# A change to a kernel

A Trainium2 kernel in Tile. Each change is traced through the code before it is run; then its result is given, and at the end why.

## The inputs

From the reference program:

~~~python
D_MODEL = 1024
BATCH = 1
SEQ = 256
DEPTH = 1
CHUNK = 64
PLE_DIM = 256
GLA_HEADS = 4
GLA_DK = 128
GLA_DV = 256
GLA_GATE_RANK = 16
GLA_GATE_TAU = 16.0
GLA_QK = GLA_HEADS * GLA_DK
GLA_V = GLA_HEADS * GLA_DV
ATT_HEADS = 16
ATT_DH = 64
ATT_W = ATT_HEADS * ATT_DH
ATT_PAST_CHUNKS = 8
REL_CLIP = 256
N_EXPERTS = 32
TOP_K = 4
D_EXPERT = D_MODEL
SWIGLU_ALPHA = 1.702
SWIGLU_LIMIT = 7.0
EPS = 1e-6
IN_SPLITS = (GLA_QK, GLA_QK, GLA_V, GLA_GATE_RANK, GLA_V, ATT_W, ATT_W, ATT_W, D_MODEL, D_MODEL)
D_IN = 2 * GLA_QK + 2 * GLA_V + GLA_GATE_RANK + 3 * ATT_W + 2 * D_MODEL
kernel_name = 'hybrid_gla_bandattn_moe_ple_block'
_drawn_inputs = setup_inputs
def setup_inputs(seed: int = 0) -> dict:
    key = jax.random.key(seed)
    ks = jax.random.split(key, 20)
    def nrm(k, shape, scale):
        return jax.random.normal(k, shape, jnp.float32) * scale
    def gain(k, shape):
        return 1.0 + nrm(k, shape, 0.05)
    D, E, F = D_MODEL, N_EXPERTS, D_EXPERT
    return {
        'x': nrm(ks[0], (BATCH, SEQ, D), 1.0),
        'p': nrm(ks[1], (DEPTH, BATCH, SEQ, PLE_DIM), 1.0),
        'ln_mix': gain(ks[2], (DEPTH, D)),
        'w_in': nrm(ks[3], (DEPTH, D, D_IN), D ** -0.5),
        'w_gk': nrm(ks[4], (DEPTH, GLA_GATE_RANK, GLA_QK), GLA_GATE_RANK ** -0.5),
        'b_gk': nrm(ks[5], (DEPTH, GLA_QK), 0.1),
        'gla_norm': gain(ks[6], (DEPTH, GLA_DV)),
        'rel_bias': nrm(ks[7], (DEPTH, ATT_HEADS, 2 * REL_CLIP + 1), 0.1),
        'w_out': nrm(ks[8], (DEPTH, D, D), D ** -0.5),
        'ln_moe': gain(ks[9], (DEPTH, D)),
        'w_router': nrm(ks[10], (DEPTH, D, E), D ** -0.5),
        'b_router': nrm(ks[11], (DEPTH, E), 0.01),
        'w1': nrm(ks[12], (DEPTH, E, D, 2 * F), D ** -0.5),
        'b1': nrm(ks[13], (DEPTH, E, 2 * F), 0.01),
        'w2': nrm(ks[14], (DEPTH, E, F, D), F ** -0.5),
        'b2': nrm(ks[15], (DEPTH, E, D), 0.01),
        'ln_ple': gain(ks[16], (DEPTH, D)),
        'w_ple_gate': nrm(ks[17], (DEPTH, D, D), D ** -0.5),
        'w_ple_proj': nrm(ks[18], (DEPTH, PLE_DIM, D), PLE_DIM ** -0.5),
        'ln_final': gain(ks[19], (D,)),
    }
def setup_inputs(seed=0):
    import zlib
    import numpy as np
    out = dict(_drawn_inputs(seed))
    spreads = {}
    factors = {'b1': 8.0, 'b2': 8.0, 'ln_ple': 6.96}
    for name, (base, spread) in spreads.items():
        noise = np.random.default_rng([zlib.crc32(name.encode()), seed]).standard_normal(out[name].shape)
        drawn = base * np.exp(spread * noise) if base else spread * noise
        out[name] = __import__('jax').numpy.asarray(drawn.astype(out[name].dtype))
    for name, factor in factors.items():
        out[name] = (out[name] * factor).astype(out[name].dtype)
    return out
~~~

## The kernel

This version passes the check below. Parts that the changes do not touch are left out, as marked.

~~~python
import itertools
from contextlib import ExitStack
import concourse.bass as bass
import concourse.tile as tile
from concourse import mybir
from concourse._compat import with_exitstack
F32 = mybir.dt.float32
F32R = mybir.dt.float32r
I32 = mybir.dt.int32
U32 = mybir.dt.uint32
AF = mybir.ActivationFunctionType
ALU = mybir.AluOpType
AX = mybir.AxisListType
PSUM = bass.MemoryType.PSUM
P = 128
D = 1024
KC = D // P
T = 256
NE = 32
CAP = 64
H_G = 4
H_A = 16
EPS = 1e-6
LIM = 7.0
ALPHA = 1.702
# ... lines 26 to 33 stand in the diff
def const_blob():
    import numpy as np
    c = np.zeros((P, C_N), np.float32)
    i = np.arange(P)
# ... lines 38 to 44 left out
    for n, L in enumerate(SMALL):
# ... lines 46 to 52 left out
def block_kernel(ctx: ExitStack, tc: tile.TileContext, x, p, ln_mix, w_in, w_gk, b_gk, gla_norm, rel_rev,
                 w_out, ln_moe, w_router, b_router, w1, b1, w2, b2, ln_ple, w_ple_gate, w_ple_proj,
                 ln_final, consts, out, dbg=None):
    nc = tc.nc
    dbg = dbg or {}
# ... lines 58 to 64 stand in the diff
    cb = cn.tile([P, C_U], F32, name="cb")
    ident = cb[:, C_ID:C_ID + P]
    eps = cb[:, C_EPS:C_EPS + 1]
# ... lines 68 to 70 left out
    Z = cb[:, C_Z:C_Z + 64].rearrange("p (h e) -> p h e", h=2)
    BH = cn.tile([P, D], F32R, name="BH")
    lnT = cn.tile([P, 24], F32, name="lnT")
    gates = cn.tile([P, 2, NE], F32, name="gates")
    posm = cn.tile([P, 2, NE], F32, name="posm")
    cnti = cn.tile([P, 1], I32, name="cnti")
    lg = cn.tile([P, 2, NE], F32, name="lg")
    sel = cn.tile([P, 2, NE], F32, name="sel")
    m8 = cn.tile([P, 2, 8], F32, name="m8")
    r1 = [cn.tile([P, 1], F32, name=f"r1_{tb}") for tb in range(2)]
    def rstd(ss, width, pool, nm, r=None):
        r = r if r is not None else pool.tile(list(ss.shape), F32, name=nm)
        nc.scalar.activation(r, ss, AF.Sqrt, bias=eps, scale=1.0 / width)
        nc.vector.reciprocal(r, r)
        return r
    def rev(a):
# ... lines 87 to 92 stand in the diff
    with ExitStack() as px:
        wk = px.enter_context(tc.tile_pool(name="wk", bufs=1))
        ps = px.enter_context(tc.tile_pool(name="ps", bufs=1, space=PSUM))
        def pa(nm):
            return ps.tile([P, 512], F32, name=nm, tag="a", bufs=4)
        def pp(nm):
            return ps.tile([P, 2, 512], F32, name=nm, tag="pp", bufs=2)
        def split(hi, lo, full):
            return nc.scalar.copy(hi, full), nc.vector.tensor_tensor(lo, full, hi.bitcast(F32), op=ALU.subtract)
        def kept(tag, bufs=1):
            wk.tile([P, 1], F32, name="place", tag=tag, bufs=bufs)
        va0 = wk.tile([P, 2, 512], F32, name="va0", tag="hh")
        jk0 = [wk.tile([P, D], F32, name="jk00", tag="hl")]
        xl = wk.tile([P, KC, T], F32R, name="xl", tag="xl")
        kept("tB1")
        warm = wk.tile([P, 1], F32, name="warm", tag="hf")
        ssg = wk.tile([P, 8], F32, name="ssg")
        ss1 = [wk.tile([P, 3], F32, name=f"ss1_{tb}") for tb in range(2)]
        top = wk.tile([P, 2, 8], F32, name="top")
# ... lines 112 to 118 stand in the diff
        wgs = wk.tile([P, KC, 32], F32R, name="wgs")
        gka = wk.tile([33, T], F32, name="gka")
        tB = [wk.tile([P, 4, T], F32, name=f"tB{gr}", tag=f"tB{gr}") for gr in range(2)]
        lnm = wk.tile([P, 512], F32, name="lnm", tag="xf", bufs=2)[0:8, 0:P]
        qk0 = wk.tile([P, 2, 4, T], F32, name="qk0", tag="hA")
        xh = wk.tile([P, KC, T], F32R, name="xh")
        jk0.append(wk.tile([P, D], F32, name="jk01", tag="sg"))
        cm = wk.tile([P, C_N - C_U], F32, name="cm")
        wgk = wk.tile([P, KC, 16], F32, name="wgk")
# ... lines 128 to 135 left out
        xfs = [wk.tile([P, 2, T], F32, name="xf", tag=t, bufs=n)
               for t, n in (("vg", 1), ("hf", 1), ("xf", 2), ("sg", 1))]
        nc.sync.dma_start(x_sb[:, 0, :], xv[:, 0, :])
        nc.scalar.dma_start(cb[:, 0:C_LS], consts[:, 0:C_LS])
        nc.scalar.dma_start(lnm, ln_mix.rearrange("o (k p) -> (o k) p", p=P))
        nc.scalar.dma_start(wgk, w_in[0, :, 2048:2064].rearrange("(k p) c -> p k c", p=P))
# ... lines 142 to 149 stand in the diff
        nc.gpsimd.dma_start(cm, consts[:, C_U:C_N])
# ... lines 151 to 157 stand in the diff
            nc.vector.tensor_tensor_reduce(jk0[0], x_sb[:, 0, :], x_sb[:, 0, :], 1.0, 0.0, op0=ALU.mult,
                                           op1=ALU.add, accum_out=ss0[:, 0:1])
            nc.scalar.activation(jk0[1][:, 0:512], x_sb[:, 1, 0:512], AF.Square, accum_out=ss0[:, 1:2])
            nc.vector.tensor_tensor_reduce(jk0[1][:, 512:D], x_sb[:, 1, 512:D], x_sb[:, 1, 512:D], 1.0, ss0[:, 1:2],
                                           op0=ALU.mult, op1=ALU.add, accum_out=ss0[:, 2:3])
            ts = [pa("t_x").rearrange("p (b t) -> p b t", b=2) for k2 in range(4)]
            tpp = pp("t_r0")
            t0, tr0 = tpp[:, 1, :], tpp[:, 0, :]
            for tb in range(2):
                for k in range(KC):
                    nc.tensor.transpose(ts[k // 2][:, k % 2, tb * P:tb * P + P], x_sb[:, tb, k * P:k * P + P], ident)
            tc.keep_in_program_order(nc.tensor.transpose(t0[:, 0:8], lnm, ident[0:8, 0:8]))
            r0 = rstd(ss0[:, 0:3:2], D, wk, "r0")
            tc.keep_in_program_order(nc.vector.tensor_copy(lnT[:, 0:8], t0[:, 0:8]))
            for tb in range(2):
                nc.tensor.matmul(tr0[:, tb * P:tb * P + P], r0[:, tb:tb + 1].to_broadcast([P, P]), ident,
                                 start=tb == 0, stop=True, skip_group_check=True)
            nc.vector.tensor_copy(rbc, tr0[:, 0:T])
        def normed(k2):
            xf, ks = xfs[k2], slice(2 * k2, 2 * k2 + 2)
            for j in range(2):
                k = 2 * k2 + j
                nc.vector.scalar_tensor_tensor(xf[:, j, :], ts[k2][:, j, :], lnT[:, k:k + 1], rbc,
                                               op0=ALU.mult, op1=ALU.mult)
            nc.scalar.copy(xh[:, ks, :], xf)
            return lambda: nc.vector.tensor_tensor(xl[:, ks, :], xf, xh[:, ks, :].bitcast(F32), op=ALU.subtract)
        def unit_steps(col0, transposed, nm, done, before=None):
# ... lines 185 to 192 stand in the diff
                    k = half * 4 + kk
                    if kk % 2 == 0:
                        wh = wk.tile([P, 2, 512], F32R, name="wh", tag="wh", bufs=4)
                        wl = wk.tile([P, 2, 512], F32R, name="wl", tag="wl", bufs=4)
                        if before is None:
                            with tc.high_priority(offset=150):
                                split(wh, wl, raw[:, kk:kk + 2, :])
                        else:
                            nc.scalar.copy(wh, raw[:, kk:kk + 2, :])
                            then = before(k // 2)
                            nc.vector.tensor_tensor(wl, raw[:, kk:kk + 2, :], wh.bitcast(F32), op=ALU.subtract)
                            then()
                    for pi, (wt, xt) in enumerate(((wh, xh), (wl, xh), (wh, xl))):
                        first = k == 0 and pi == 0
                        last = k == KC - 1 and pi == 2
                        if before is not None:
                            for c in range(8 * (kk % 2)):
                                nc.tensor.matmul(av[:, c % 4, :], wt[:, c // 4, c % 4 * P:c % 4 * P + P],
                                                 xt[:, k - 1 + c // 4, :], start=k == 1 and pi == 0 and c in (0, 2),
                                                 stop=last, skip_group_check=True)
                        elif transposed:
                            for c in range(4):
                                nc.tensor.matmul(av[:, c, :], wt[:, kk % 2, c * P:c * P + P], xt[:, k, :],
                                                 start=first and c % 2 == 0, stop=last, skip_group_check=True)
                        elif half == 0 or kk < 2:
                            for tb in range(2):
                                nc.tensor.matmul(av[:, tb, :], xt[:, k, tb * P:tb * P + P], wt[:, kk % 2, :],
                                                 start=first, stop=last)
                    ws.append((wh, wl))
                    if transposed and k == KC - 1:
                        done(av)
                    if transposed or half == 0 or kk < 2:
                        yield
                if half and not transposed:
                    for tb in range(2):
                        for kk in range(2, 4):
                            wh, wl = ws[4 + kk]
                            for pi, (wt, xt) in enumerate(((wh, xh), (wh, xl), (wl, xh))):
                                nc.tensor.matmul(av[:, tb, :], xt[:, 4 + kk, tb * P:tb * P + P], wt[:, kk % 2, :],
                                                 start=False, stop=kk == 3 and pi == 2)
# ... lines 233 to 237 left out
            for step in unit_steps(*args[:3], r.append, *args[3:]):
                pass
            return r[0]
# ... lines 241 to 248 stand in the diff
            def q_done(av):
                nc.scalar.mul(rev(qaT), av.rearrange("p c (b t) -> p (c b) t", b=2), 0.125)
            yield from unit_steps(3088 + c0, True, "u_qa", q_done)
# ... lines 252 to 255 left out
        with tc.tile_pool(name="gl", bufs=1, side="right") as gl:
            qT = gl.tile([P, H_G, T], F32, name="qT")
            kT = gl.tile([P, H_G, T], F32, name="kT")
# ... lines 259 to 263 left out
            steps = itertools.chain(unit_steps(512, True, "u_kg", lambda av: nc.scalar.copy(kT, av)), att_steps(0, *att0))
            def fill(n):
                for step in itertools.islice(steps, n):
                    pass
            gl_order = px.enter_context(ExitStack())
            gl_order.enter_context(tc.manual_schedule(engines={mybir.EngineType.PE}))
# ... lines 270 to 273 left out
            for k in range(KC):
                for pi, xt in enumerate((xh, xl)):
                    nc.tensor.matmul(tg[0:32, 0:T], wgs[:, k, :], xt[:, k, :], start=k == 0 and pi == 0,
                                     stop=k == KC - 1 and pi == 1)
# ... lines 278 to 280 left out
            g = gl.tile([P, 2, 512], F32, name="g")
            e0 = gl.tile([P, 2, 512], F32, name="e0")
# ... lines 283 to 290 left out
            bT = gl.tile([P, H_G, T], F32, name="bT")
# ... lines 292 to 306 left out
            for li, L in enumerate(LEVELS + (1,)):
                hf = L // 2
                if L > 1:
# ... lines 310 to 319 left out
                    nc.vector.tensor_tensor(vw(Mf, hf), vw(qf, hf), vw(E, hf), op=ALU.mult)
                    nc.vector.tensor_tensor(vw(Mf, 0), vw(kf, 0), vw(E, 0), op=ALU.mult)
# ... lines 322 to 325 left out
                if L >= 64:
# ... lines 327 to 332 left out
                    else:
                        nblk = P // L
                        for h in range(H_G):
                            for tb in range(2):
                                for j in range(nblk):
                                    o = tb * P + j * L
                                    nc.tensor.matmul(tr[64 * j:64 * j + hf, (2 * h + tb) * hf:(2 * h + tb) * hf + hf],
                                                     M[:, h, o:o + hf], M[:, h, o + hf:o + L],
                                                     start=h == 0 and tb == 0, stop=h == H_G - 1 and tb == 1,
                                                     skip_group_check=True)
                        for j in range(nblk):
                            o = j * L
                            nc.scalar.copy(
                                sT[64 * j:64 * j + hf, :, 0:3:2, o + hf:o + L],
                                tr[64 * j:64 * j + hf, 0:8 * hf].rearrange("p (h b t) -> p h b t", h=H_G, b=2))
                else:
# ... lines 349 to 362 left out
                    if n % 2 == 1:
                        for j in range(2):
                            nc.vector.tensor_tensor(
                                prod[:, n - 1 + j, :].rearrange("p (c t) -> p c t", t=32),
                                tsm[:, j * T:j * T + T].rearrange("p (c t) -> p c t", t=32),
                                MK[:, n - 1 + j:n + j, :].to_broadcast([P, 8, 32]), op=ALU.mult)
            sdg = gl.tile([P, T], F32, name="sdg")
            nc.vector.tensor_reduce(sdg, prod.rearrange("p l c -> p c l"), axis=AX.X, op=ALU.add)
            for i in range(4):
# ... lines 372 to 378 stand in the diff
        at = atx.enter_context(tc.tile_pool(name="at", bufs=1, side="right", reuse_waits="tile"))
        for gr in range(2):
            if gr == 0:
                qaT, kaT, va, sgB = att0
            else:
# ... lines 384 to 387 left out
                for i, step in enumerate(att_steps(gr, qaT, kaT, va, sgB)):
                    if i in AHEAD:
                        load_ahead(1, ring2)
            for c in range(4):
# ... lines 392 to 401 left out
                nm = at.tile([P, 2, 2], F32, name="nm", tag="nm", bufs=2)
# ... lines 403 to 410 left out
                for hh in range(2):
                    nc.vector.tensor_tensor(ss_[:, hh, :], tSs[hh][:, 0:384], BT[:, hh, :], op=ALU.add)
                    for qb, (q0, q1) in enumerate(((0, 128), (128, 384))):
                        nc.vector.tensor_reduce(nm[:, hh, qb:qb + 1], ss_[:, hh, q0:q1], axis=AX.X, op=ALU.max,
                                                negate=True)
                        nc.scalar.activation(ss_[:, hh, q0:q1], ss_[:, hh, q0:q1], AF.Exp,
                                             bias=nm[:, hh, qb:qb + 1], accum_out=sm[:, hh, qb:qb + 1])
                    nc.vector.reciprocal(sm[:, hh, :], sm[:, hh, :])
                    for qb, (q0, q1) in enumerate(((0, 128), (128, 384))):
                        nc.vector.tensor_scalar(ss_[:, hh, q0:q1], ss_[:, hh, q0:q1], sm[:, hh, qb:qb + 1], None,
                                                op0=ALU.mult)
                    tP = pa("t_P")
                    for b in range(3):
                        nc.tensor.transpose(tP[:, b * P:b * P + P], ss_[:, hh, b * P:b * P + P], ident)
# ... lines 425 to 435 left out
                nc.vector.tensor_tensor(tB[gr][:, c, :].rearrange("p (b t) -> p b t", b=2), rev(tY[:, 0:T]),
                                        sgB[:, c, :].rearrange("p (b t) -> p b t", b=2), op=ALU.mult)
        hA = wk.tile([P, 2, D], F32, name="hA", tag="hA")
        def gla_values(hf):
            vg = wk.tile([P, 2, 512], F32, name="vg", tag="vg")
            nc.scalar.copy(vg, unit(1024 + 512 * hf, False, "u_vg"))
            return vg
        def gla_silu(hf):
            ur = unit(2064 + 512 * hf, False, "u_rg")
            sg = wk.tile([P, 2, 512], F32, name="sg", tag="sg", bufs=1)
            nc.scalar.activation(sg, ur, AF.Sigmoid)
            hv = hA[:, :, 512 * hf:512 * hf + 512]
            if hf:
                nc.vector.tensor_tensor(sg, ur, sg, op=ALU.mult)
                nc.vector.tensor_tensor(hv, hv, sg, op=ALU.mult)
            else:
                nc.vector.tensor_tensor(hv, ur, sg, op=ALU.mult)
        def gla_gate(hf):
            ur = unit(6160 + 512 * hf, False, "u_gA")
            for tb in range(2):
                sg = wk.tile([P, 512], F32, name="sgA", tag="xf", bufs=2)
                nc.scalar.activation(sg, ur[:, tb, :], AF.Sigmoid)
                hv = hA[:, tb, 512 * hf:512 * hf + 512]
                nc.vector.tensor_tensor(hv, hv, sg, op=ALU.mult)
        def gla_out(hf, vg):
            tOs = []
            for tb in range(2):
                tO = pa("t_O")
                tOs.append(tO)
                for hh in range(2):
                    h = 2 * hf + hh
                    ov = tO[:, hh * T:hh * T + T]
                    vs = slice(hh * T, hh * T + T)
# ... lines 469 to 474 left out
                    n = 4 * hf + 2 * tb + hh
                    nc.scalar.activation(jk, ov, AF.Square, accum_out=ssg[:, n:n + 1])
            rg = rstd(ssg[:, 4 * hf:4 * hf + 4], T, wk, f"rg{hf}")
            for tb in range(2):
                hv = hA[:, tb, 512 * hf:512 * hf + 512]
                on = hv if hf else wk.tile([P, 512], F32, name="on", tag="xf", bufs=2)
                for hh in range(2):
                    nc.vector.scalar_tensor_tensor(on[:, hh * T:hh * T + T], tOs[tb][:, hh * T:hh * T + T],
                                                   rg[:, 2 * tb + hh:2 * tb + hh + 1], gnb, op0=ALU.mult, op1=ALU.mult)
                if not hf:
                    nc.vector.tensor_tensor(hv, hv, on, op=ALU.mult)
        braw = wk.tile([P, D], F32, name="braw", tag="sg", bufs=1)
        for i in range(4):
            nc.gpsimd.dma_start(braw[32 * i:32 * i + 32, :], b1[0, :, D * (i % 2):D * (i % 2) + D])
        bhi = wk.tile([P, D], F32R, name="bhi", tag="hh")
        tc.keep_in_program_order(nc.scalar.copy(bhi, braw))
# ... lines 491 to 499 stand in the diff
        atx.close()
        ring5 = ctx.enter_context(tc.tile_pool(name="ring5", bufs=N5, side="right", reuse_waits="tile"))
        def out_prep(hf):
            if hf:
# ... lines 504 to 508 left out
            for tb in range(2):
                t = (pp("t_h")[:, 0, :] if hf else pa("t_h")).rearrange("p (j t) -> p j t", j=4)
                for j in range(4):
                    k = 4 * hf + j
                    nc.tensor.transpose(t[:, j, :], hA[:, tb, k * P:k * P + P], ident)
                hf_ = wk.tile([P, 4, P], F32, name="hf_", tag="hf" if tb == 0 else "tB0" if hf else "xf", bufs=1 + (tb and not hf))
                with tc.high_priority(offset=150):
                    nc.vector.tensor_tensor(hf_, t, tB[hf][:, :, tb * P:tb * P + P], op=ALU.add)
                    split(hh_[:, tb], hl_[:, tb], hf_)
# ... lines 518 to 525 stand in the diff
                    wl = wk.tile([P, D], F32R, name="wl", tag="wl", bufs=4)
                    split(wh, wl, raw[:, j, :])
                    ws.append((wh, wl))
            return ws
        def out_proj(hf, ws, hs, tb, js, dhs=(0, 1)):
            hh_, hl_ = hs
            for j in js:
                wh, wl = ws[j]
                for dh in dhs:
                    for pi, (wt, ht) in enumerate(((wh, hh_), (wh, hl_), (wl, hh_))):
                        nc.tensor.matmul(ax[tb][dh], ht[:, tb, j, :], wt[:, dh * 512:dh * 512 + 512],
                                         start=hf == 0 and j == 0 and pi == 0, stop=hf == 1 and j == 3 and pi == 2)
# ... lines 538 to 545 left out
        load_ahead(N5, ring5)
# ... lines 547 to 554 left out
        x1T = [wk.tile([P, KC, P], F32, name="x1T", tag=t) for t in ("hh", "hl")]
        def route_add(tb, dh):
            xs_ = x_sb[:, tb, dh * 512:dh * 512 + 512]
            nc.vector.tensor_tensor(xs_, xs_, ax[tb][dh], op=ALU.add)
            jk1 = wk.tile([P, 512], F32, name="jk1", tag="hf", bufs=1)
            nc.scalar.activation(jk1, xs_, AF.Square, accum_out=ss1[tb][:, dh:dh + 1])
# ... lines 561 to 568 stand in the diff
            rstd(ss1[tb][:, 0:1], D, None, "r1", r1[tb])
        def route_logits(tl, tb, half):
            for j in range(4):
                nc.tensor.matmul(tl[:, 0:NE], x1T[tb][:, 4 * half + j, :], wr[:, 4 * half + j, :],
                                 start=half == 0 and j == 0, stop=half == 1 and j == 3)
        def route_top(tb, tl):
            nc.vector.scalar_tensor_tensor(lg[:, tb, :], tl[:, 0:NE], r1[tb], brb, op0=ALU.mult, op1=ALU.add)
# ... lines 576 to 579 left out
        with tc.manual_schedule(engines=main_engines):
# ... lines 581 to 605 left out
            nc.tensor.matmul(tp[:, 0:NE], LST, sel[:, 0, :], start=True, stop=True, skip_group_check=True)
            nc.tensor.matmul(tp[:, NE:2 * NE], ONES, sel[:, 0, :], start=False, stop=False, skip_group_check=True)
# ... lines 608 to 612 left out
            nc.tensor.matmul(tp[:, NE:2 * NE], LST, sel[:, 1, :], start=False, stop=True, skip_group_check=True)
            for tb in range(2):
                nc.vector.scalar_tensor_tensor(posm[:, tb, :], tp[:, tb * NE:tb * NE + NE], 1.0, sel[:, tb, :],
                                               op0=ALU.add, op1=ALU.mult)
        if "x1" in dbg:
            nc.sync.dma_start(dbg["x1"].rearrange("(t p) d -> p t d", p=P), x_sb)
    mo = ctx.enter_context(tc.tile_pool(name="mo", bufs=1, reuse_waits="tile"))
    ring3 = ctx.enter_context(tc.tile_pool(name="ring3", bufs=N3, reuse_waits="tile"))
    ring4 = ctx.enter_context(tc.tile_pool(name="ring4", bufs=N4, reuse_waits="tile"))
# ... lines 622 to 643 stand in the diff
            for j in range(2):
                nc.vector.tensor_scalar(oh[:, tb, j, :], IOTA[:, 0:CAP], posm[:, tb, e + j:e + j + 1], r1[tb],
                                        op0=ALU.is_equal, op1=ALU.mult)
# ... lines 647 to 653 stand in the diff
                                lnT[:, 8 + k:8 + k + n].rearrange("p (k o) -> p k o", o=1).to_broadcast([P, n, w]),
                                op=ALU.mult)
    def gather_round(dst, oh, r):
        t = pm("t_g")
        for j in range(4):
            gather_mm(t[:, j * P:j * P + P], oh, 4 * r + j, j == 0)
        gather_scale(dst, t, 4 * r, 4, P)
    def new_xT():
        return mo.tile([P, KC, P], F32, name="xT", tag="xT", bufs=2)
    def bias_rows(e):
        zs = mo.tile([P, 2, CAP], F32R, name="zs", tag="zs", bufs=1)
        src = Z[:, :, e:e + 1] if isinstance(e, int) else Z[:, :, e]
        nc.gpsimd.tensor_copy(zs, src.to_broadcast([P, 2, CAP]))
        return zs.rearrange("p h s -> p (h s)")
    def first_layer_bias(h, zsel):
        for bk in range(2):
            nc.tensor.matmul(h[:, bk, :], zsel, BH[:, bk * 512:bk * 512 + 512], start=True, stop=False,
                             skip_group_check=True)
    def first_layer(h, stat, ws, ks):
# ... lines 673 to 680 stand in the diff
        xg = mo.tile([P, 512], F32, name="xg", tag="xg", bufs=1)
        nc.vector.tensor_scalar(xg, hv[:, :, 0], LIM, None, op0=ALU.min)
        sg = mo.tile([P, 512], F32, name="sgm", tag="sgm", bufs=1)
        nc.scalar.activation(sg, xg, AF.Sigmoid, scale=ALPHA)
# ... lines 685 to 706 stand in the diff
        nc.vector.scalar_tensor_tensor(yl, y, gs, yh.bitcast(F32), op0=ALU.mult, op1=ALU.subtract)
        return yh, yl
    def scatter_sel(pos, gate):
        go = mo.tile([P, 2, P], F32, name="go", tag="go", bufs=1)
        for tb in range(2):
            nc.vector.tensor_scalar(go[:, tb, :], IOTA, pos(tb), gate(tb), op0=ALU.is_equal, op1=ALU.mult)
        t = pm("t_st")
        for tb in range(2):
            nc.tensor.transpose(t[:, tb * P:tb * P + P], go[:, tb, :], ident)
        gs = mo.tile([P, 1], F32, name="gs", tag="gs", bufs=3)
        jg = mo.tile([P, T], F32, name="jg", tag="go")
        nc.scalar.activation(jg, t[:, 0:T], AF.Copy, accum_out=gs)
        st = mo.tile([P, T], F32R, name="st", tag="stT", bufs=2)
        nc.vector.tensor_scalar(st, t[:, 0:T], 0.0, None, op0=ALU.not_equal)
        return st, gs
    def scatter(st, ys, dst, last, tbs=(0, 1), first=False):
        for tb in tbs:
            for dh in range(2):
                for i, y in enumerate(ys):
                    nc.tensor.matmul(dst[tb][dh], st[64 * dh:64 * dh + 64, tb * P:tb * P + P], y[64 * dh:64 * dh + 64, :],
                                     start=first and i == 0, stop=last and i == 1, skip_group_check=True)
    def scatter_T(st, ys, dst):
# ... lines 729 to 735 stand in the diff
            for dh in range(2):
                c = slice(dh * 512, dh * 512 + 512)
                nc.vector.tensor_tensor(x2[:, tb, c], (src or x2)[:, tb, c], rows[tb][dh], op=ALU.add)
    def rows_T(last):
        dst = [ps.tile([P, 512], F32, name="x2T", tag=f"acc{i // 2}{i % 2}") for i in range(4)]
# ... lines 741 to 747 stand in the diff
    with tc.high_priority(offset=100):
        oh = one_hots(0)
    def gate_values():
        t = pm("t_n")
        for tb in range(2):
            nc.tensor.matmul(t[:, 0:NE], ONES, sel[:, tb, :], start=tb == 0, stop=tb == 1)
        gt = mo.tile([P, 132], F32, name="gt", tag="go")
        ew, es, cnt = gt[:, 0:64].rearrange("p (b e) -> p b e", b=2), gt[:, 64:66], gt[:, 66:67]
        tc.keep_in_program_order(
            nc.vector.tensor_tensor(ew, lg, m8[:, :, 0:1].to_broadcast([P, 2, NE]), op=ALU.subtract))
        nc.scalar.activation(ew, ew, AF.Exp)
        nc.vector.tensor_tensor(ew, ew, sel, op=ALU.mult)
        nc.vector.tensor_reduce(es, ew, axis=AX.X, op=ALU.add)
        nc.vector.reciprocal(es, es)
        for tb in range(2):
            nc.vector.tensor_scalar(gates[:, tb, :], ew[:, tb, :], es[:, tb:tb + 1], None, op0=ALU.mult)
        nc.vector.tensor_reduce(cnt, t[:, 0:NE], axis=AX.X, op=ALU.max)
        nc.vector.tensor_copy(cnti, cnt)
    acc = [[ps.tile([P, 512], F32, name=f"acc{tb}{dh}") for dh in range(2)] for tb in range(2)]
    def bias2():
        tgT = pm("t_gT")
        for tb in range(2):
# ... lines 770 to 791 stand in the diff
                t = pm("t_pp")
                for k in range(2):
# ... lines 794 to 807 stand in the diff
        return lambda: nc.vector.scalar_tensor_tensor(gl_[:, j, :], raw[k2][:, j, :], col, gh[:, j, :].bitcast(F32),
                                                      op0=ALU.mult, op1=ALU.subtract)
    wg = []
    pend = None
    xTn = ohn = None
    ppj = lfb = None
    with tc.manual_schedule(engines={mybir.EngineType.PE}):
        for e in range(NE):
            q = e % 2
            if q == 0:
                if e:
                    xT = xTn
                if e + 2 < NE:
                    xTn = new_xT()
# ... lines 822 to 830 stand in the diff
            h = ps.tile([P, 2, 512], F32, name="h", tag="h", bufs=1)
            first_layer_bias(h, bias_rows(e))
            stat = lambda k: xc[:, k, 64 * q:64 * q + 64]
            if e == 0:
                gather_round(xT, oh, 0)
                gather_round(xT, oh, 1)
                gate_values()
            if e == NE - 1:
                first_layer(h, stat, ws, range(2))
                scatter(*pend, acc, True)
                add_rows(acc, src=x_sb)
                first_layer(h, stat, ws, range(2, KC))
            else:
                first_layer(h, stat, ws, range(KC))
# ... lines 845 to 848 left out
            if e == NE - 1:
# ... lines 850 to 855 left out
            elif 1 < e < NE - 2 + q:
                gather_round(xTn, ohn, q)
            aT = act_T(a)
            ys = second_layer(aT, ws, gs)
            pend = (st, ys)
        raw = gate_raw()
    def junk():
        return mo.tile([P, 512], F32, name="jt", tag="xg", bufs=1)
# ... lines 864 to 871 stand in the diff
                hb = ps.tile([P, 2, 512], F32, name="t_r", tag="h", bufs=1)
                rows = [[hb[:, dh, :] for dh in range(2)], None]
                scatter(*more, rows, True, (0,), True)
            for q in range(4):
                tv = x2T[q].rearrange("p (k t) -> p k t", k=2)
                hi = x2h[:, 2 * q:2 * q + 2, :]
                nc.scalar.copy(hi, tv)
# ... lines 879 to 886 stand in the diff
            def rows_done(tb):
                if more is not None:
                    add_rows(rows, (tb,))
                for dh in range(2):
                    nc.scalar.activation(junk(), x2[:, tb, cs[dh]], AF.Square,
                                         accum_out=s2[:, 2 * tb + dh:2 * tb + dh + 1])
            def rows_norm():
                if "x2" in dbg:
                    nc.sync.dma_start(dbg["x2"].rearrange("(t p) d -> p t d", p=P), x2)
                nc.vector.tensor_tensor(r2, s2[:, 0:4:2], s2[:, 1:4:2], op=ALU.add)
                rstd(r2, D, mo, None, r2)
                nc.scalar.activation(dm, eps, AF.Sigmoid)
            def gate_mm(t, tb, c, k):
                gh, gl_ = wg[k // 2 * 2][:, k % 2, c], wg[k // 2 * 2 + 1][:, k % 2, c]
                for i, (xp, gp) in enumerate(((x2h, gh), (x2l, gh), (x2h, gl_))):
                    nc.tensor.matmul(t, xp[:, k, tb * P:tb * P + P], gp, start=k == 0 and i == 0,
                                     stop=k == KC - 1 and i == 2)
            def gated(t, tb, c):
                xs = x3[:, tb, c]
                nc.scalar.activation(xs, t, AF.Sigmoid, scale=r2[:, tb:tb + 1])
                nc.vector.tensor_tensor(xs, xs, ppj[:, tb, c], op=ALU.mult)
                nc.vector.tensor_tensor(xs, xs, x2[:, tb, c], op=ALU.add)
                if c.start == 0:
                    nc.gpsimd.tensor_tensor(x4[:, tb, c], xs, lfb[:, c], op=ALU.mult)
            def squares(tb, c, i):
                nc.scalar.activation(junk()[:, 0:c.stop - c.start], x3[:, tb, c], AF.Square,
                                     accum_out=s3[:, 3 * tb + i:3 * tb + i + 1])
            def normed(tb, n):
                rv = r3[:, tb:tb + 1]
                nc.vector.tensor_reduce(rv, s3[:, 3 * tb:3 * tb + n], axis=AX.X, op=ALU.add)
                rstd(rv, D, mo, None, rv)
            def scaled_out(tb):
                rv = r3[:, tb:tb + 1]
                if tb:
                    nc.scalar.mul(x4[:, tb, cs[0]], x4[:, tb, cs[0]], rv)
                else:
                    nc.vector.tensor_scalar(x4[:, tb, cs[0]], x4[:, tb, cs[0]], rv, None, op0=ALU.mult)
                nc.vector.scalar_tensor_tensor(x4[:, tb, cs[1]], x3[:, tb, cs[1]], rv, lfb[:, cs[1]], op0=ALU.mult,
                                               op1=ALU.mult)
                for dh in range(2):
                    (nc.scalar if dh and tb else nc.sync).dma_start(out[0, tb * P:tb * P + P, cs[dh]], x4[:, tb, cs[dh]])
            t2 = [pm("t_gate") for dh in range(2)]
            c3 = [slice(0, 512), slice(512, 768), slice(768, D)]
# ... lines 930 to 938 left out
            lows = [gate_split(raw, k) for k in range(3, 5)]
# ... lines 940 to 978 left out
    order = itertools.cycle([ring4] * N4 + [ring] * N1 + [ring3] * N3)
    with tc.If(most > CAP):
        with tc.For_i(0, NE, 1) as ev:
            ws = expert_weights(ev)
# ... lines 983 to 1031 left out
    for i, (shape, dtype) in enumerate(_OUTS):
# ... lines 1033 to 1039 left out
~~~

## The check

Each version is built for the chip and then run in the instruction-level simulator with its race detector on. The run must end, and the outputs must be finite and agree with the reference within bounds. A version can fail by a data race, a semaphore race, a deadlock, NaN or inf, wrong values, a read of memory that it has not written, or a refusal by the build. The simulator fills memory that was never written with NaN and refuses most reads of bytes that still belong to an earlier tile. Tile gives a tile its slot at its first write; tiles of one tag take their slots in the order in which the code first writes them, while other ready work may be reordered; a deadlock over slots is found when the kernel is built.

## Change 1, to the kernel above

~~~diff
--- before.py
+++ after.py
@@ -26,8 +26,10 @@
 NEG = -1.0e30
 LEVELS = (256, 128, 64, 32, 16, 8, 4, 2)
 SMALL = (32, 16, 8, 4, 2)
-N0, N1, N2, N3, N4, N5 = 1, 5, 3, 4, 6, 2
-AHEAD = (8, 12, 16)
+N1, N2, N3, N4, N5 = 3, 1, 2, 3, 1
+AHEAD = (8,)
+RJ = 2
+KM = KC // RJ
 FILL = (1, 1, 6, 4, 3, 3, 3, 3, 3, 3, 3, 0)
 C_ID, C_EPS, C_LS, C_ON, C_IO, C_Z, C_U, C_MK = 0, 128, 129, 257, 385, 513, 577, 833
 C_N = 1025
@@ -58,7 +60,6 @@
     def bc_rows(ap, n):
         return bass.AP(tensor=ap.tensor, offset=ap.offset, ap=[[0, P], [1, n]])
     cn = ctx.enter_context(tc.tile_pool(name="cn", bufs=1))
-    ring0 = ctx.enter_context(tc.tile_pool(name="ring0", bufs=N0))
     ring = ctx.enter_context(tc.tile_pool(name="ring", bufs=N1))
     x_sb = cn.tile([P, 2, D], F32, name="x_sb")
     xv = x.rearrange("b (t p) d -> p (b t) d", p=P)
@@ -87,6 +88,9 @@
         a = a if len(a.shape) == 2 else a.rearrange("p a b -> p (a b)")
         n = a.shape[1]
         return bass.AP(tensor=a.tensor, offset=a.offset + P - 1, ap=[list(a.ap[0]), [P, n // P], [-1, P]])
+    def cols(k, base=0):
+        m, j = divmod(k, RJ)
+        return slice(base + m * P * RJ + j, base + (m + 1) * P * RJ, RJ)
     loads = ctx.enter_context(ExitStack())
     loads.enter_context(tc.manual_schedule(engines={mybir.EngineType.SP}))
     main_engines = {mybir.EngineType.PE, mybir.EngineType.Activation, mybir.EngineType.DVE}
@@ -112,7 +116,7 @@
         rest = wk.tile([P, 2, NE], F32, name="rest")
         brb = wk.tile([P, NE + 64], F32, name="brb")[:, 0:NE]
         wr = wk.tile([P, KC, NE], F32, name="wr")
-        lnr = wk.tile([16, P], F32, name="lnr")
+        wk.tile([P, P], F32, name="room0")
         kept("wh", 4)
         kept("wl", 4)
         sT = wk.tile([P, H_G, 3, P], F32, name="sT")
@@ -142,8 +146,6 @@
         nc.sync.dma_start(x_sb[:, 1, :], xv[:, 1, :])
         nc.gpsimd.memset(warm, 1.0)
         nc.scalar.activation(warm, warm, AF.Sqrt)
-        for i, a in enumerate((ln_moe, ln_ple)):
-            nc.scalar.dma_start(lnr[8 * i:8 * i + 8, :], a.rearrange("o (k p) -> (o k) p", p=P))
         for i in range(2):
             nc.gpsimd.dma_start(wga[16 * i:16 * i + 16, :], w_gk[0])
         nc.gpsimd.dma_start(wga[32:33, :], b_gk)
@@ -151,7 +153,8 @@
         nc.gpsimd.dma_start(cb[:, C_LS:C_U], consts[:, C_LS:C_U])
         nc.gpsimd.dma_start(gnb, bc_rows(gla_norm, T))
         nc.gpsimd.dma_start(brb, bc_rows(b_router, NE))
-        nc.gpsimd.dma_start(wr, w_router[0].rearrange("(k p) e -> p k e", p=P))
+        nc.gpsimd.dma_start(wr.rearrange("p (m j) e -> p m j e", j=RJ),
+                            w_router[0].rearrange("(m p j) e -> p m j e", p=P, j=RJ))
         U = cm[:, 0:T]
         MK = cm[:, C_MK - C_U:C_MK - C_U + 192].rearrange("p (l t) -> p l t", l=6)
         with tc.high_priority():
@@ -185,8 +188,9 @@
             acc = pp(nm)
             av = acc.rearrange("p a (b t) -> p (a b) t", b=2) if transposed else acc
             ws = []
+            raws = ring.tile([P, KC, 512], F32, name="w_raw", tag="w")
             for half in range(2):
-                raw = ring.tile([P, 4, 512], F32, name="w_raw", tag="w")
+                raw = raws[:, 4 * half:4 * half + 4, :]
                 nc.sync.dma_start(raw, w_in[0, half * 512:half * 512 + 512, col0:col0 + 512]
                                   .rearrange("(k p) c -> p k c", p=P))
                 for kk in range(4):
@@ -241,8 +245,8 @@
         ahead = []
         def load_ahead(n, pool):
             for k in range(len(ahead), len(ahead) + n):
-                w = pool.tile([P, 2048], F32, name="w_raw", tag="w")
-                nc.sync.dma_start(w, w1[0, 0, k * P:k * P + P, :])
+                w = pool.tile([P, 4096], F32, name="w_raw", tag="w")
+                nc.sync.dma_start(w, w1[0, 0, k * 256:k * 256 + 256, :].rearrange("(p j) c -> p (j c)", j=RJ))
                 ahead.append(w)
         def att_steps(gr, qaT, kaT, va, sgB):
             c0 = 512 * gr
@@ -372,7 +376,6 @@
                 nc.scalar.copy(sT[32 * i:32 * i + 32, :, 0:3:2, 32 * i:32 * i + 32],
                                sdg[32 * i:32 * i + 32, :].rearrange("p (h b t) -> p h b t", h=H_G, b=2))
             fill(40)
-            load_ahead(N0, ring0)
             gl_order.close()
         ring2 = ctx.enter_context(tc.tile_pool(name="ring2", bufs=N2, side="right", reuse_waits="tile"))
         atx = ExitStack()
@@ -491,9 +494,15 @@
         tc.keep_in_program_order(nc.scalar.copy(BH[0:64, :], braw[0:64, :]))
         tc.keep_in_program_order(nc.vector.tensor_tensor(BH[64:128, :], braw[64:128, :],
                                                          bhi[64:128, :].bitcast(F32), op=ALU.subtract))
+        lnr = wk.tile([2 * KM, P * RJ], F32, name="lnr", tag="hf")
+        for i, a in enumerate((ln_moe, ln_ple)):
+            nc.gpsimd.dma_start(lnr[KM * i:KM * i + KM, :], a.rearrange("o (m q) -> (o m) q", m=KM))
         t0 = pa("t_ln2")
-        nc.tensor.transpose(t0[:, 0:16], lnr, ident[0:16, 0:16])
-        nc.vector.tensor_copy(lnT[:, 8:24], t0[:, 0:16])
+        n2 = 2 * KM
+        for j in range(RJ):
+            nc.tensor.transpose(t0[:, j * n2:j * n2 + n2], lnr[:, j::RJ], ident[0:n2, 0:n2])
+        nc.vector.tensor_copy(lnT[:, 8:24].rearrange("p (i j) -> p j i", j=RJ),
+                              t0[:, 0:16].rearrange("p (j i) -> p j i", j=RJ))
         for k in range(KC):
             tc.keep_in_program_order(
                 nc.vector.tensor_scalar(wr[:, k, :], wr[:, k, :], lnT[:, 8 + k:9 + k], None, op0=ALU.mult))
@@ -518,8 +527,9 @@
             return hh_, hl_
         def out_weights(hf):
             ws = []
+            raws = ring.tile([P, 4, D], F32, name="w_raw", tag="w")
             for k2 in range(2 * hf, 2 * hf + 2):
-                raw = ring.tile([P, 2, D], F32, name="w_raw", tag="w")
+                raw = raws[:, 2 * (k2 % 2):2 * (k2 % 2) + 2, :]
                 nc.sync.dma_start(raw, w_out[0, k2 * 256:k2 * 256 + 256, :].rearrange("(k p) c -> p k c", p=P))
                 for j in range(2):
                     wh = wk.tile([P, D], F32R, name="wh", tag="wh", bufs=4)
@@ -561,8 +571,7 @@
         def route_T(tb, half):
             t = pp("t_1")[:, 0, :].rearrange("p (k t) -> p k t", k=4)
             for j in range(4):
-                k = 4 * half + j
-                nc.tensor.transpose(t[:, j, :], x_sb[:, tb, k * P:k * P + P], ident)
+                nc.tensor.transpose(t[:, j, :], x_sb[:, tb, cols(4 * half + j)], ident)
             (nc.scalar.copy if half else nc.vector.tensor_copy)(x1T[tb][:, 4 * half:4 * half + 4, :], t)
         def route_r(tb):
             nc.vector.tensor_tensor(ss1[tb][:, 0:1], ss1[tb][:, 0:1], ss1[tb][:, 1:2], op=ALU.add)
@@ -622,22 +631,21 @@
     ps = ctx.enter_context(tc.tile_pool(name="ps2", bufs=1, space=PSUM, reuse_waits="tile"))
     def pm(nm):
         return ps.tile([P, 512], F32, name=nm, tag="m", bufs=2)
-    rest_of = [ring4, ring4, ring, ring4, ring, ring4, ring, ring4, ring4, ring, ring] + [ring3] * N3
-    order = itertools.chain(rest_of, itertools.cycle([ring0] * N0 + [ring2] * N2 + [ring5] * N5 + rest_of))
+    rest_of = [ring4, ring, ring4, ring4, ring, ring] + [ring3] * N3
+    order = itertools.chain(rest_of, itertools.cycle([ring2] * N2 + [ring5] * N5 + rest_of))
     def slot_tile(dt, nm, pool=None):
-        return (pool or next(order)).tile([P, 2048], dt, name=nm, tag="w")
-    def slot(src, pool=None):
-        w = slot_tile(F32, "w_raw", pool)
-        n = src.shape[0] // P
-        if n > 1:
-            nc.sync.dma_start(w.rearrange("p (k c) -> p k c", k=n), src.rearrange("(k p) c -> p k c", p=P))
-        else:
-            nc.sync.dma_start(w, src)
+        return (pool or next(order)).tile([P, 4096], dt, name=nm, tag="w")
+    def halves(dt, *nms):
+        w = slot_tile(dt, nms[0])
+        return w[:, 0:2048], w[:, 2048:4096]
+    def slot(src):
+        w = slot_tile(F32, "w_raw")
+        nc.sync.dma_start(w, src.rearrange("(p j) c -> p (j c)", p=P))
         return w
     def expert_weights(e, k0=0):
         es_ = slice(e, e + 1) if isinstance(e, int) else bass.ds(e, 1)
-        return ([slot(w1[0, es_, k * P:k * P + P, :].rearrange("o p c -> (o p) c")) for k in range(k0, KC)]
-                + [slot(w2[0, es_, k * 256:k * 256 + 256, :].rearrange("o p c -> (o p) c")) for k in range(4)])
+        return ([slot(w1[0, es_, k * 256:k * 256 + 256, :].rearrange("o p c -> (o p) c")) for k in range(k0, KM)]
+                + [slot(w2[0, es_, k * 512:k * 512 + 512, :].rearrange("o p c -> (o p) c")) for k in range(2)])
     def one_hots(e):
         oh = mo.tile([P, 2, 2, CAP], F32, name="oh", tag="oh", bufs=2)
         for tb in range(2):
@@ -647,7 +655,7 @@
         return oh.rearrange("p b j s -> p b (j s)")
     def gather_mm(t, oh, k, first):
         for tb in range(2):
-            nc.tensor.matmul(t, x_sb[:, tb, k * P:k * P + P], oh[:, tb, :], start=first and tb == 0, stop=tb == 1,
+            nc.tensor.matmul(t, x_sb[:, tb, cols(k)], oh[:, tb, :], start=first and tb == 0, stop=tb == 1,
                              skip_group_check=True)
     def gather_scale(dst, t, k, n, w):
         nc.vector.tensor_tensor(dst[:, k:k + n, :], t.rearrange("p (k s) -> p k s", s=w),
@@ -673,8 +681,8 @@
         for k in ks:
             for bk in range(2):
                 for half in range(2):
-                    c = half * 1024 + bk * 512
-                    nc.tensor.matmul(h[64 * half:64 * half + 64, bk, :], stat(k), ws[k][:, c:c + 512],
+                    c = k % RJ * 2048 + half * 1024 + bk * 512
+                    nc.tensor.matmul(h[64 * half:64 * half + 64, bk, :], stat(k), ws[k // RJ][:, c:c + 512],
                                      start=False, stop=k == KC - 1, skip_group_check=True)
     def glu(h):
         hv = h.rearrange("p a (f two) -> p (a f) two", two=2)
@@ -685,22 +693,24 @@
         xl_ = mo.tile([P, 512], F32, name="xlin", tag="xlin", bufs=1)
         nc.vector.tensor_scalar(xl_, hv[:, :, 1], LIM, -LIM, op0=ALU.min, op1=ALU.max)
         nc.vector.scalar_tensor_tensor(xl_, xl_, 1.0, xg, op0=ALU.add, op1=ALU.mult)
-        nc.vector.tensor_tensor(xl_, xl_, sg, op=ALU.mult)
-        return xl_
+        a = mo.tile([P, 4, P], F32, name="a", tag="sgm", bufs=1)
+        nc.vector.tensor_tensor(a, xl_.rearrange("s (p c) -> s c p", c=4), sg.rearrange("s (p c) -> s c p", c=4),
+                                op=ALU.mult)
+        return a
     def act_T(a):
         t = pm("t_a")
         for c in range(4):
-            nc.tensor.transpose(t[:, c * P:c * P + P], a[:, c * P:c * P + P], ident)
+            nc.tensor.transpose(t[:, c * P:c * P + P], a[:, c, :], ident)
         aT = mo.tile([P, 4, P], F32, name="aT", tag="xg", bufs=1)
         nc.scalar.copy(aT, t.rearrange("p (c s) -> p c s", c=4))
         return aT
     def second_layer(aT, ws, gs):
         y = pm("y")
         for kk in range(8):
-            w = ws[8 + kk // 2].rearrange("p (k c) -> p k c", k=2)
+            w = ws[KM + kk // 4].rearrange("p (k c) -> p k c", k=4)
             for dh in range(2):
                 nc.tensor.matmul(y[64 * dh:64 * dh + 64, :], aT[:, kk % 4, 64 * (kk // 4):64 * (kk // 4) + 64],
-                                 w[:, kk % 2, dh * 512:dh * 512 + 512], start=kk == 0, stop=kk == 7)
+                                 w[:, kk % 4, dh * 512:dh * 512 + 512], start=kk == 0, stop=kk == 7)
         yh = mo.tile([P, 512], F32R, name="yh", tag="yh", bufs=1)
         nc.scalar.mul(yh, y, gs)
         yl = mo.tile([P, 512], F32R, name="yl", tag="yl", bufs=1)
@@ -729,7 +739,7 @@
         for i, y in enumerate(ys):
             for k in range(KC):
                 c = 64 * (k // 4)
-                nc.tensor.matmul(dst[k // 2][:, (k % 2) * T:(k % 2) * T + T], y[c:c + 64, (k % 4) * P:(k % 4) * P + P],
+                nc.tensor.matmul(dst[k // 2][:, (k % 2) * T:(k % 2) * T + T], y[c:c + 64, cols(k % 4)],
                                  st[c:c + 64, :], start=False, stop=i == 1, skip_group_check=True)
     def add_rows(rows, tbs=(0, 1), src=None):
         for tb in tbs:
@@ -741,7 +751,7 @@
         for k in range(KC):
             for tb in range(2):
                 nc.tensor.matmul(dst[k // 2][:, (k % 2) * T + tb * P:(k % 2) * T + tb * P + P],
-                                 x2[:, tb, k * P:k * P + P], ident, start=k % 2 == 0 and tb == 0, stop=last,
+                                 x2[:, tb, cols(k)], ident, start=k % 2 == 0 and tb == 0, stop=last,
                                  skip_group_check=True)
         return dst
     xT = new_xT()
@@ -770,22 +780,23 @@
             nc.tensor.transpose(tgT[0:NE, tb * P:tb * P + P], gates[:, tb, :], ident)
         gT = mo.tile([NE, T], F32, name="gT", tag="go")
         nc.scalar.copy(gT, tgT[0:NE, 0:T])
-        b2s = slot_tile(F32, "b2s")[0:NE, 0:D]
+        b2s = ring2.tile([P, 2048], F32, name="b2s", tag="s")[0:NE, 0:D]
         nc.gpsimd.dma_start(b2s, b2[0])
         for tb in range(2):
             for dh in range(2):
                 nc.tensor.matmul(acc[tb][dh], gT[:, tb * P:tb * P + P], b2s[:, dh * 512:dh * 512 + 512],
                                  start=True, stop=False, skip_group_check=True)
     def ple_proj():
-        pp_ = slot_tile(F32, "p_sb").rearrange("p (z b c) -> p z b c", z=4, b=2)
+        pp_, w = halves(F32, "p_sb")
+        pp_ = pp_.rearrange("p (z b c) -> p z b c", z=4, b=2)
         p_sb, pT = pp_[:, 0], pp_[:, 1]
         nc.gpsimd.dma_start(p_sb, p.rearrange("i b (t p) d -> p (i b t) d", p=P))
-        w = slot(w_ple_proj[0]).rearrange("p (k c) -> p k c", k=2)
-        ppj = slot_tile(F32, "ppj", ring2).rearrange("p (b c) -> p b c", b=2)
+        nc.sync.dma_start(w, w_ple_proj[0].rearrange("(p j) c -> p (j c)", p=P))
+        w = w.rearrange("p (k c) -> p k c", k=2)
         t = pm("t_pT")
         for k in range(2):
             for tb in range(2):
-                nc.tensor.transpose(t[:, k * T + tb * P:k * T + tb * P + P], p_sb[:, tb, k * P:k * P + P], ident)
+                nc.tensor.transpose(t[:, k * T + tb * P:k * T + tb * P + P], p_sb[:, tb, k::2], ident)
         nc.scalar.copy(pT, t.rearrange("p (k t) -> p k t", k=2))
         for tb in range(2):
             for dh in range(2):
@@ -794,14 +805,17 @@
                     nc.tensor.matmul(t, pT[:, k, tb * P:tb * P + P], w[:, k, dh * 512:dh * 512 + 512],
                                      start=k == 0, stop=k == 1)
                 nc.scalar.copy(ppj[:, tb, dh * 512:dh * 512 + 512], t)
-        return ppj
     def gate_raw():
-        return [slot(w_ple_gate[0, k2 * 256:k2 * 256 + 256, :]).rearrange("p (k c) -> p k c", k=2) for k2 in range(4)]
+        raw = []
+        for k4 in range(2):
+            raw.extend(halves(F32, "w_raw"))
+            for k2 in range(2 * k4, 2 * k4 + 2):
+                nc.sync.dma_start(raw[k2], w_ple_gate[0, k2 * 256:k2 * 256 + 256, :].rearrange("(p j) c -> p (j c)", p=P))
+        return [r.rearrange("p (k c) -> p k c", k=2) for r in raw]
     def gate_split(raw, k):
         k2, j = divmod(k, 2)
         if j == 0:
-            wg.extend((slot_tile(F32R, "gh").rearrange("p (k c) -> p k c", k=2),
-                       slot_tile(F32R, "gl").rearrange("p (k c) -> p k c", k=2)))
+            wg.extend(t.rearrange("p (k c) -> p k c", k=2) for t in halves(F32R, "gh"))
         gh, gl_ = wg[-2:]
         col = lnT[:, 16 + k:17 + k]
         nc.scalar.mul(gh[:, j, :], raw[k2][:, j, :], col)
@@ -822,9 +836,10 @@
                     ohn = one_hots(e + 2)
             if e == NE - 2:
                 order = filter(lambda r: r is not ring2, order)
-                ppj = ple_proj()
-                lfb = slot_tile(F32, "lfb", ring2)[:, 0:D]
-                x2 = slot_tile(F32, "x2", ring2).rearrange("p (b c) -> p b c", b=2)
+                px2 = slot_tile(F32, "x2", ring2).rearrange("p (z b c) -> p z b c", z=2, b=2)
+                ppj, x2 = px2[:, 0], px2[:, 1]
+                ple_proj()
+                lfb = ring2.tile([P, 2048], F32, name="lfb", tag="s")[:, 0:D]
                 nc.gpsimd.dma_start(lfb, bc_rows(ln_final, D))
             ws = expert_weights(e) if e else ahead + expert_weights(0, len(ahead))
             xc = xT
@@ -864,8 +879,7 @@
     def tail(raw, x2T, more):
         with tc.manual_schedule(engines=main_engines):
             wg.clear()
-            x2h = slot_tile(F32R, "x2h").rearrange("p (k t) -> p k t", k=KC)
-            x2l = slot_tile(F32R, "x2l").rearrange("p (k t) -> p k t", k=KC)
+            x2h, x2l = (t.rearrange("p (k t) -> p k t", k=KC) for t in halves(F32R, "x2h"))
             gate_split(raw, 0)()
             if more is not None:
                 scatter_T(*more, x2T)
@@ -879,8 +893,7 @@
                 nc.vector.tensor_tensor(x2l[:, 2 * q:2 * q + 2, :], tv, hi.bitcast(F32), op=ALU.subtract)
                 if q % 2:
                     gate_split(raw, (q + 1) // 2)()
-            x3 = slot_tile(F32, "x3").rearrange("p (b c) -> p b c", b=2)
-            x4 = slot_tile(F32, "x4").rearrange("p (b c) -> p b c", b=2)
+            x3, x4 = (t.rearrange("p (b c) -> p b c", b=2) for t in halves(F32, "x3"))
             sm = mo.tile([P, 164], F32, name="sm")
             s2, r2, s3, r3, dm = sm[:, 0:4], sm[:, 4:6], sm[:, 6:12], sm[:, 12:14], sm[:, 14:15]
             cs = [slice(0, 512), slice(512, D)]
~~~

### Trace

1. The hunks in order.
- Constants: pools shrink to N1..N5 = 3, 1, 2, 3, 1; `RJ = 2`, `KM = 4`; `ring0` goes.
- `cols(k)`: a column slice of step 2.
- `lnr` leaves the head; an unwritten `room0` is declared; the early `lnr` loads go.
- `wr` is loaded as `(m p j)`.
- `unit_steps`, `out_weights`: one tag `w` tile of 16 KiB for two DMAs.
- `load_ahead`: `[P, 4096]`, 256 rows each; the `ring0` call goes.
- New `lnr` `[8, 256]` on tag `hf`, two transposes into `t0`.
- `route_T`, `gather_mm`, `scatter_T`, `rows_T` use `cols`.
- Slot order, `halves`, `slot`, `expert_weights` (4 + 2 tiles).
- `first_layer`, `second_layer` indices; `glu` writes a new tile `a` on tag `sgm`.
- `b2s`, `lfb` move to a new tag `s` in `ring2`; `ple_proj`, `gate_raw`, `gate_split`, `x2h/x2l`, `x3/x4` use halves.

2. Does the new layout agree on both sides of each contraction? `cols(0)` = 0:256:2, `cols(1)` = 1:256:2, `cols(5)` = 513:768:2, `cols(7)` = 769:1024:2, 128 elements each. Partition p of chunk k is feature 256m + 2p + j.
- w1: `(p j) c -> p (j c)` on 256 rows puts row 256m + 2p + j at column j·2048; `ws[k // RJ][:, c]` with `c = k % RJ * 2048 + ...` reads it. Largest end: 2048 + 1024 + 512 + 512 = 4096, in bounds.
- `wr[p, (m j), e]` is row 256m + 2p + j, the same.
- `lnr[KM*i + m, q]` is feature 256m + q; the transpose of `lnr[:, j::2]` gives `t0[p, 8j + 4i + m]`. The copy sends it to `lnT[:, 8 + 2(4i + m) + j]` = 8 + 8i + k, which is what `8 + k` and `16 + k` read.
All three match the gathered `xT`.

3. Second layer. `slot` on 512 rows gives j = 4: `w[p, c, :]` is row 512·k + 4p + c. `a[s, c, p]` = `xl_[s, 4p + c]`, and rows 64·half of `h` carry features 512·half + f. So `aT[:, kk % 4, 64*(kk//4):]` holds feature 512(kk//4) + 4p + kk%4, against `ws[KM + kk // 4][:, kk % 4]`. The arithmetic agrees for kk = 0, 5 and 7.

4. The tail layout. `scatter_T` at k = 5: c = 64, `cols(1)`, output feature 512 + 1 + 2p, equal to `cols(5)` used by `rows_T`. `w_ple_gate` chunk k2 half j is row 256·k2 + 2p + j, scaled by `lnT[:, 16 + k]`. `p_sb[:, tb, k::2]` pairs with `w_ple_proj` row 2p + k. `p_sb` and `pT` occupy columns 0:1024, `w` 2048:4096, disjoint. The values close.

5. The new tile in `glu`. The printed lines are:
- `sg = mo.tile([P, 512], F32, name="sgm", tag="sgm", bufs=1)`, written by `nc.scalar.activation(sg, xg, AF.Sigmoid, scale=ALPHA)`;
- `a = mo.tile([P, 4, P], F32, name="a", tag="sgm", bufs=1)`;
- `nc.vector.tensor_tensor(a, xl_.rearrange(...), sg.rearrange(...), op=ALU.mult)`.
Tag `sgm` has one slot. At e = 0 the sigmoid is the first write of `sg`, so `sg` takes that slot. Can `a` get a slot at its first write? A slot is freed when the tile's release comes, and the release depends on every accessor of the tile. The only reader of `sg` is the `tensor_tensor`, which is also the first write of `a`. So `a` waits for the release of `sg`, the release waits for the `tensor_tensor`, and the `tensor_tensor` waits for the slot of `a`. That is a cycle of length one instruction, present on the first expert.

6. Does a line break it? Three candidates are tested.
- `mo` is opened with `reuse_waits="tile"`, and no printed line gives tag `sgm` a second slot.
- The old code wrote `nc.vector.tensor_tensor(xl_, xl_, sg, op=ALU.mult)`, in place on one tile, so no new slot was asked for.
- Other tags shared with one slot differ: `aT` on `xg` is written by the copy from `t`, after the last read of `xg` in `scalar_tensor_tensor(xl_, xl_, 1.0, xg, ...)`; `jg` on `go` reads `t`, not `go`. In neither does one instruction read the old tile and first write the new.
The write is also a permutation, `a[s, 128c + p]` from `sg[s, 4p + c]`, so it could not be treated as an in-place update. The cycle stands on every schedule, and a deadlock over slots is found at build.

7. `lnr` on tag `hf`, one slot. Earlier holders are `warm` and one `xf` of `xfs`, whose last readers sit in `normed`, long before. The next holder is `hf_` in `out_prep`, written after; the readers of `lnr` are the two transposes, which need only the DMA and a `pa` slot. Both DMAs cover partitions 0:4 and 4:8, all that the transposes read. `t0[:, 0:16]` is written in 0:8 and 8:16 before the copy. With the removed early loads no explicit wait goes, since the readers follow the new DMAs.

8. Slot counts of tag `w`. `ahead` now gets 1 (`AHEAD = (8,)`, `ring2`) + 1 (`ring5`) = 2 tiles; `expert_weights(0, 2)` adds k = 2, 3 and two w2 tiles, giving 6 with w2 at index 4 and 5 = `KM`, `KM + 1`. `rest_of` holds ring4 three times, ring three times, ring3 twice, equal to N4, N1, N3; the cycle has 10 slots for 6 per expert. After the filter 9 remain for the tail: 2 raw, 4 gate pairs, `x2h`, `x3` make 8, plus leftovers of expert 31 that release after `second_layer`. Lines 930 to 978 decide the rest and, all but line 939, are left out.

9. Space. Old rings: 21 slots × 8192 B = 172,032 B. New: 10 × 16,384 = 163,840 B plus tag `s` in `ring2`, 1 × 8192 B, total 172,032 B, unchanged at the peak. During attention: old ring0 + ring + ring2 = 9 × 8 = 72 KiB; new 48 + 16 + 8 = 72 KiB. `b2s` is read in `bias2`, whose call is not printed; `lfb` is first written at e = 30. No growth appears.

10. Operand legality. The strided reads (`cols`, `j::RJ`, `k::2`) are fp32 free-dimension steps in SBUF on partition-stepping dim 0; `y[c:c + 64, cols(k % 4)]` is an F32R stationary operand with step 2, on whose legality the Trainium skill does not say. It remains a possible refusal, traced in the tail.

11. Weighing. The index work of steps 2 to 4 agrees and the space is level. The one certain fault is step 5: `a` and `sg` share the single `sgm` slot while one instruction reads `sg` and first writes `a`. A refusal on the strided F32R operand is only possible. The forecast is a deadlock over slots reported when the kernel is built.

Verdict before the run: it deadlocks (chance of passing: 6 in 100).

### Result

The version deadlocked.

~~~text
DeadlockException: Deadlock detected!
Tile lfb_6407 (needed by I-6408, InstDMACopy from kernel.py::843) is waiting for a slot of tag 's' of pool 'ring2' (bufs=1); all of that tag's slots are held by b2s_3035.
Tile zs_3096 (needed by I-3097, InstTensorCopy from kernel.py::674) is waiting for a slot of tag 'zs' (without tag= or offset=, a tile's tag is its name) of pool 'mo' (bufs=1); all of that tag's slots are held by zs_2974.
Tile a_2911 (needed by I-2912, InstTensorTensor from kernel.py::697) is waiting for a slot of tag 'sgm' of pool 'mo' (bufs=1); all of that tag's slots are held by sgm_2906.
Tile oh_3550 (needed by I-3551, InstTensorScalarPtr from kernel.py::653) is waiting for a slot of tag 'oh' (without tag= or offset=, a tile's tag is its name) of pool 'mo' (bufs=2); all of that tag's slots are held by oh_3078, oh_3314.
Tile w_raw_3087 (needed by I-3088, InstDMACopy from kernel.py::643) is waiting for a slot of tag 'w' of pool 'ring4' (bufs=3); all of that tag's slots are held by w_raw_2819, w_raw_2821, w_raw_3083.
If the tiles on a line above must be live at the same time, raise bufs= for their tag or give some of them another tag.
  line 1048, in kernel: with _tile.TileContext(nc) as tc:
~~~

## Trying a fix

Step 5 found this fault. The message's a_2911, needed by I-2912 at line 697, waits for the slot of tag `sgm` held by sgm_2906, which that same `tensor_tensor` reads. The lfb, zs, oh and w_raw lines are likely waits behind it. Tag `xg` is already free there.

~~~diff
--- before.py
+++ after.py
@@ -694,5 +694,5 @@
         nc.vector.tensor_scalar(xl_, hv[:, :, 1], LIM, -LIM, op0=ALU.min, op1=ALU.max)
         nc.vector.scalar_tensor_tensor(xl_, xl_, 1.0, xg, op0=ALU.add, op1=ALU.mult)
-        a = mo.tile([P, 4, P], F32, name="a", tag="sgm", bufs=1)
+        a = mo.tile([P, 4, P], F32, name="a", tag="xg", bufs=1)
         nc.vector.tensor_tensor(a, xl_.rearrange("s (p c) -> s c p", c=4), sg.rearrange("s (p c) -> s c p", c=4),
                                 op=ALU.mult)
~~~

`a` now needs `xg` released, and its last readers, the sigmoid and `scalar_tensor_tensor`, precede the permuting multiply. `aT` follows `a` in that slot: its copy reads only `t`, after the four transposes. Both tiles are 2048 bytes per partition, so space is unchanged. The risk is a left-out line placing an `xg` tile between them, or a hidden fault in the tail, such as slot order or the strided F32R operand. A pass is likely. Chance of passing: 83 in 100.

The patched version passed the check.

The run confirms that with `a` on `xg` the kernel builds and agrees with the reference in the simulator; the patched version was not run on a chip. The patch cures the fault, gives up no part of the change and shows no lost overlap in the printed lines, since `a` already needed the last reader of `xg` and the copy into `aT` already needed the transposes. No printed line repeats the slip.

## Why change 1 failed

The rule comes from the check's description of Tile, not from a skill page: a tile gets its slot at its first write, so on a tag with one slot that write cannot also be a read of the tile that holds the slot. Before the change the product went in place into `xl_`, whose slot was already held, and it needed no new one.

On a chip. The build stops while the instructions are being ordered, so no program exists and nothing reaches a chip.

The trace in hindsight. Step 5 decided it, with the right cause. The message settles step 6's question: `reuse_waits="tile"` did not break the cycle.

Step 8's count holds: `px2` is drawn from `ring2` by name, and the filter takes `ring2` out of the order, so `ppj` and `x2` hold none of the 9 slots that remain for the tail.

The patched version keeps `y[c:c + 64, cols(k % 4)]`, so step 10's strided F32R operand is accepted by build and simulator; that settles nothing about the chip. It also keeps the ring counts, so the tail fits its slots.

Step 8 rested on left-out tail lines, step 9 on the unprinted call of `bias2`, and step 7's list of `hf` holders covered printed lines only. The passing run bears out their conclusions.

To carry over. When a change puts a new tile on an existing tag, as where an in-place operation becomes a write to such a tile, check whether the instruction that first writes the new tile reads the tile whose slot it must take. With `bufs=1` that is the tile written before it on the tag.
